# A change to a kernel

A Trainium2 kernel in raw Bass. Each change is traced through the code before it is run; then its result is given, and at the end why.

## The inputs

From the reference program:

~~~python
D_MODEL = 1024
BATCH = 1
SEQ = 512
DEPTH = 2
GRID_W = 64
CTX_LEN = 256
N_MIXERS = 4
EPS = 1e-6
NEG_INF = -1e30
CHUNK = 64
HG_HEADS = 8
HG_DK = 128
HG_DV = D_MODEL // HG_HEADS
HG_IN = 3 * HG_HEADS * HG_DK + HG_HEADS * HG_DV + D_MODEL
SSM_D_INNER = 2 * D_MODEL
SSM_HEADDIM = 64
SSM_HEADS = SSM_D_INNER // SSM_HEADDIM
SSM_GROUPS = 4
SSM_STATE = 128
SSM_CONV = 5
SSM_CONV_DIM = SSM_D_INNER + 2 * SSM_GROUPS * SSM_STATE
SSM_IN_DIM = SSM_D_INNER + SSM_CONV_DIM + 2 * SSM_HEADS
POOL_WINDOWS = (2, 4, 8, 16)
POOL_GROUP = D_MODEL // len(POOL_WINDOWS)
ATT_HEAD_DIM = 64
ATT_Q_HEADS = D_MODEL // ATT_HEAD_DIM
ATT_KV_HEADS = 4
ATT_WINDOW = 128
ATT_BLOCK = 128
ROPE_THETA = 10000.0
FFN_HIDDEN = -(-8 * D_MODEL // (3 * 256)) * 256
N_OCC = tuple((DEPTH - m + N_MIXERS - 1) // N_MIXERS for m in range(N_MIXERS))
kernel_name = "hybrid_interleaved_dit_prefix_ctx"
~~~

The reference program's inputs, by name, type and shape:

~~~text
x: float32 [1, 512, 1024]
c: float32 [1, 1024]
ctx: float32 [1, 256, 1024]
c_ctx: float32 [1024]
ada_w: float32 [2, 1024, 6144]
ada_b: float32 [2, 6144]
norm_w: float32 [2, 2, 1024]
ffn_w_in: float32 [2, 1024, 5632]
ffn_w_out: float32 [2, 2816, 1024]
final_norm_w: float32 [1024]
hg_w_in: float32 [1, 1024, 5120]
hg_lb: float32 [2, 3, 1024]
hg_norm_w: float32 [1, 128]
hg_w_out: float32 [1, 1024, 1024]
ssm_w_in: float32 [1, 1024, 5184]
ssm_conv_w: float32 [1, 5, 3072]
ssm_conv_b: float32 [1, 3072]
ssm_dt_bias: float32 [1, 2, 32]
ssm_a_log: float32 [1, 2, 32]
ssm_d: float32 [1, 32]
ssm_norm_w: float32 [1, 2048]
ssm_w_out: float32 [1, 2048, 1024]
pool_w: float32 [0, 4, 256, 256]
pool_scale: float32 [0, 1024]
att_w_qkv: float32 [0, 1024, 1536]
att_sink: float32 [0, 16]
att_w_out: float32 [0, 1024, 1024]
~~~

## The kernel

This version passes the check below. Parts that the changes do not touch are left out, as marked.

~~~python
from contextlib import ExitStack
import concourse.bass as bass
from concourse import mybir
F32 = mybir.dt.float32
F32R = mybir.dt.float32r
BF16 = mybir.dt.bfloat16
I32 = mybir.dt.int32
ALU = mybir.AluOpType
ACT = mybir.ActivationFunctionType
P = 128
D = 1024
KT = D // P
NLAT, NCTX = 512, 256
T = NLAT + NCTX
NBLK = T // P
LBLK = NLAT // P
EPS = 1e-6
SEGS = ((0, NLAT), (NLAT, NCTX))
HEADS = 8
CH = 64
NCH = T // CH
# ... lines 22 to 25 left out
FFN = 2816
FH = FFN // P // 2
DI = 2048
GROUPS = 4
HPG = 8
HP = 64
NH = GROUPS * HPG
# ... lines 33 to 39 left out
PAN_HG = 0
PAN_HGO = PAN_HG + 5 * HEADS
PAN_F0 = PAN_HGO + KT
PAN_DT = PAN_F0 + 2 * (2 * FH + KT)
PAN_SS = PAN_DT + 1
PAN_SO = PAN_SS + 10 * GROUPS
PAN_F1 = PAN_SO + 2 * KT
# ... lines 47 to 52 stand in the diff
        self.c, self.half = c, half
    def __add__(self, n):
        return At(self.c + n, self.half)
    @property
    def slot(self):
        return self.c % 2
    @property
    def turn(self):
        return self.half + self.c // 2
    @property
    def n(self):
        return self.half * 2 + self.c
# ... lines 65 to 71 stand in the diff
            dt = dt[0] if dt else F32
            n = 2 if dt == BF16 else 4
            for d in shape[1:]:
# ... lines 75 to 86 stand in the diff
            *[(f"w{w}{i}", (P, FH, P), F32R) for i in (0, 1) for w in ("hi", "lo")],
            ("hhi", (P, KT, T), F32R), ("hlo", (P, KT, T), F32R))
    W = 4 * T
    N = limit - 4 * W
# ... lines 91 to 109 stand in the diff
        ("wx0", (P, GW)), ("wx1", (P, GW)), ("st0", (P, GW)), ("st1", (P, GW)),
        ("sc0", (P, GW)), ("sc1", (P, GW)), ("yb", (P, GT, NLAT)), ("ytm", (P, LBLK, GW)))
    run(R, ("ofin", (P, LBLK, D)))
    return m
def program(nc, x, c, ctx_x, c_ctx, ada_w, ada_b, norm_w, ffn_w_in, ffn_w_out, final_norm_w, hg_w_in, hg_lb,
            hg_norm_w, hg_w_out, ssm_w_in, ssm_conv_w, ssm_conv_b, ssm_dt_bias, ssm_a_log, ssm_d, ssm_norm_w,
            ssm_w_out, out):
    with ExitStack() as ctx:
        m = memory(nc)
        G = ctx.enter_context(nc.psum_tensor("G", [P, 2, 1024], F32))
        S = ctx.enter_context(nc.psum_tensor("S", [P, 4, 512], F32))
        Gq = G[:, :, :].rearrange("p s (h n) -> p (s h) n", h=2)
        Sf = S[:, :, :].rearrange("p b n -> p (b n)")
        PAIR = (Sf[:, 0:1024], Sf[:, 1024:2048])
# ... lines 124 to 131 stand in the diff
            dskin negz halo dtv dts pdt dtT negm xt eq xp tap conv ytr stc sm em cbs mm yo yd xw ds dsm ymc ym2
            ytt ya yz ysq yr ynorm yh yl fn ft fo ps""".split()
        s = {n: ctx.enter_context(nc.semaphore("s_" + n)) for n in names}
        took = (s["took0"], s["took1"])
        raw, whi, wlo = ([m[f"{n}{i}"] for i in (0, 1)] for n in ("raw", "whi", "wlo"))
        sq, hn = ([m[f"{n}{i}"] for i in (0, 1)] for n in ("sq", "hn"))
        ident, ones = m["ident"], m["ones"]
# ... lines 139 to 142 left out
        def block(ap, b):
            return ap[:, b * P:(b + 1) * P]
# ... lines 145 to 147 left out
        def load_panel(sp, pn, src, kt):
            if pn.past(2):
                sp.wait_ge(s["lo"], pn.n - 1)
            sp.dma_start(raw[pn.slot][:, 0:kt, :], src).then_inc(s[f"raw{pn.slot}"], 16)
        def split_hi(act, pn, kt):
            act.wait_ge(s[f"raw{pn.slot}"], (pn.turn + 1) * 16)
            if pn.past(2):
                act.wait_ge(s["pan"], pn.n - 1)
            act.activation(whi[pn.slot][:, 0:kt, :], raw[pn.slot][:, 0:kt, :], ACT.Copy).then_inc(s["hi"], 1)
        def split_lo(dve, pn, kt):
# ... lines 158 to 164 stand in the diff
            for k in range(kt):
                if need is not None:
                    need(k)
                for i, (w, r) in enumerate(((whi, rhi), (whi, rlo), (wlo, rhi))):
                    for t0, n in segs:
                        ins = pe.matmul(G[:, tl.slot, t0:t0 + n], w[pn.slot][:, k, :],
# ... lines 171 to 177 stand in the diff
            nt = segs[-1][0] + segs[-1][1]
            for j in range(KT):
                ready(act, j)
                if 8 * N + j >= 2:
                    act.wait_ge(s["sqd"], 8 * N + j - 1)
                act.activation(sq[j % 2][:, 0:nt], xt[:, j, 0:nt], ACT.Square).then_inc(s["sq"], 1)
        def norm_act(act, xt, N, segs, ready, l, i):
            squares_act(act, xt, N, segs, ready)
            for j in range(KT):
                act.wait_ge(s["hn"], 8 * N + j + 1)
                for g, (t0, n) in enumerate(segs):
                    ins = act.activation(m["hhi"][:, j, t0:t0 + n], hn[j % 2][:, t0:t0 + n], ACT.Identity,
                                         bias=mod(l, 3 * i, j, g))
                ins.then_inc(s["hhi"], 1)
        def norm_pe(pe, N, K, nb):
            for j in range(KT):
                pe.wait_ge(s["sq"], 8 * N + j + 1)
# ... lines 195 to 199 left out
        def spread_pe(pe, K, nb, to):
            pe.wait_ge(s["rstd"], K + 1)
            for b in range(nb):
                ins = pe.matmul(block(to, b), m["rstd"][:, b:b + 1].to_broadcast([P, P]), ident[:, :],
                                start=True, stop=True)
            ins.then_inc(s["rbc"], 1)
        def mean_dve(dve, nb, n):
            dve.tensor_scalar(m["stat"][:, 0:nb], S[:, 0, 0:nb], 1.0 / n, EPS, ALU.mult, ALU.add)\
               .then_inc(s["stat"], 1)
        def rsqrt_pool(pool, K, nb):
# ... lines 210 to 215 stand in the diff
            dve.wait_ge(s["rbc"], K + 1)
            def scaled(j):
                if j >= 2:
                    dve.wait_ge(s["hlo"], 8 * N + j - 1)
                for g, (t0, n) in enumerate(segs):
# ... lines 221 to 224 left out
            def low(j):
                dve.wait_ge(s["hhi"], 8 * N + j + 1)
                for g, (t0, n) in enumerate(segs):
                    ins = dve.scalar_tensor_tensor(m["hlo"][:, j, t0:t0 + n], hn[j % 2][:, t0:t0 + n],
                                                   mod(l, 3 * i, j, g), f32(m["hhi"][:, j, t0:t0 + n]),
                                                   ALU.add, ALU.subtract)
                ins.then_inc(s["hlo"], 1)
# ... lines 232 to 236 left out
        def h_need(pe, N):
            return lambda k: pe.wait_ge(s["hlo"], 8 * N + k + 1)
        def tile_ready(base):
            def ready(eng, j):
                tl = base + j
                eng.wait_ge(took[tl.slot], tl.turn + 1)
            return ready
        def x_loaded(eng, j):
            eng.wait_ge(s["x"], NBLK * 2)
        heads = HEADS
        th, lf, cum, kr, qr, qe, kd, gs, sin, gl, att, kdtm, mask = (
# ... lines 248 to 265 left out
        def hg_tensor_scan(pe, hp, h, step):
            pair = PAIR[(step - 1) % 2]
            bank = 2 * ((step - 1) % 2)
            if step == 1:
                pe.wait_ge(s["og0"], h + 1)
                v = hp + 4
                pe.wait_ge(took[v.slot], v.turn + 1)
# ... lines 273 to 281 left out
            elif step == 4:
# ... lines 283 to 285 left out
                for d in (0, 1):
                    for c in range(NCH):
                        col, kc, qc = (NBLK * d + c // 2) * CH, chunks(kr[d][:, :])[:, c, :], chunks(qr[d][:, :])[:, c, :]
# ... lines 289 to 326 left out
            ins.then_inc(s["step"], 1)
        STEPS_AFTER = {0: (1,), 1: (2, 3), 2: (4, 5, 6), 3: (7, 8), 4: (9, 10)}
        def hg_tensor(pe, hg, hn_, hp, h, pn_par, ps_par):
            for j in range(5):
# ... lines 331 to 337 stand in the diff
        def step_done(eng, h, step):
            eng.wait_ge(s["step"], 9 * h + step)
        def hg_scalar(act, hg, hn_, hp, h, pn_par, ps_par):
            for j in range(5):
                if hg is not None:
                    pn = hg + j
# ... lines 344 to 349 left out
                if hg is not None:
                    tile = G[:, pn.slot, 0:T]
                    if j == 0:
                        if h is not None:
                            act.wait_ge(s["qk"], hn_)
                        ins = act.activation(m["qs"][:, :], tile, ACT.Silu)
                    elif j == 1:
                        ins = act.activation(gs[pn_par][:, :], tile, ACT.Silu)
                    elif j in (2, 3):
# ... lines 359 to 364 stand in the diff
                            act.wait_ge(s["sig"], 4 * hn_ + d + 1)
                            act.activation(lf[d][:, :], lf[d][:, :], ACT.Ln, bias=m["lb"][:, d, bass.ds(hn_, 1)],
                                           scale=m["oml"][:, d, bass.ds(hn_, 1)]).then_inc(s["lf"], 1)
                    if j == 4:
                        for d in (0, 1):
                            act.wait_ge(s["dif"], 4 * hn_ + 2 * d + 1)
# ... lines 371 to 373 left out
                            act.wait_ge(s["dif"], 4 * hn_ + 2 * d + 2)
                            act.activation(kd[d][:, :], kd[d][:, :], ACT.Exp, scale=-1.0)
                            act.wait_ge(s["eq"], 2 * hn_ + d + 1)
                            act.activation(kr[d][:, :], kr[d][:, :], ACT.Exp, scale=-1.0).then_inc(s["ex"], 1)
                if h is not None and j == 0:
                    step_done(act, h, 1)
                    act.activation(m["vtm"][:, :, :].rearrange("p b n -> p (b n)"), PAIR[0][:, 0:T],
                                   ACT.Copy).then_inc(s["vtm"], 1)
                if h is not None and j == 1:
                    for d in (0, 1):
                        step_done(act, h, 2 + d)
                        act.activation(kdtm[d][:, :, :].rearrange("p b n -> p (b n)"),
                                       PAIR[1 - d][:, 0:T], ACT.Copy).then_inc(s["kdtm"], 1)
        def states(dve, h, step):
            bank = 2 * ((step - 1) % 2)
            for d, cc, bk, pos in ds_place(step - 5, step - 5):
# ... lines 390 to 394 left out
                else:
                    dve.wait_ge(own, 11 * h + i)
                    dve.scalar_tensor_tensor(to, sin[d][:, cc, :], gl[d][:, cc:cc + 1], new,
                                             ALU.mult, ALU.add).then_inc(own, 1)
        def hg_vector(dve, hg, hn_, hp, h, pn_par, ps_par):
            for j in range(5):
# ... lines 401 to 432 left out
                if hg is not None and j == 3:
                    for d in (0, 1):
                        tl = hg + 2 + d
                        dve.wait_ge(took[tl.slot], tl.turn + 1)
                        dve.tensor_scalar(lf[d][:, :], th[d][:, :], 0.5, 0.5, ALU.mult, ALU.add)\
                            .then_inc(s["sig"], 1)
                    for d in (0, 1):
                        dve.wait_ge(s["sig"], 4 * hn_ + d + 1)
                        dve.tensor_scalar(th[d][:, :], th[d][:, :], -0.5, 0.5, ALU.mult, ALU.add)\
                            .then_inc(s["sig"], 1)
                if hg is not None and j == 4:
                    for d in (0, 1):
                        back = slice(None, None, -1 if d else 1)
                        dve.wait_ge(s["lf"], 2 * hn_ + d + 1)
                        dve.tensor_tensor_scan(cum[d][:, back], m["segm"][:, :], lf[d][:, back], 0.0,
                                               ALU.mult, ALU.add).then_inc(s["cum"], 1)
                    for d in (0, 1):
                        dve.wait_ge(s["cum"], 2 * hn_ + d + 1)
# ... lines 451 to 453 left out
                if h is not None and j == 4:
# ... lines 455 to 457 left out
                    dve.scalar_tensor_tensor(m["osb"][:, :], m["osb"][:, :], m["colA"][:, COL_GN:COL_GN + 1],
                                             PAIR[1][:, 0:T], ALU.mult, ALU.mult).then_inc(s["og0"], 1)
                    dve.wait_ge(s["og0"], h + 2)
                    dve.tensor_tensor(m["og"][:, bass.ds(h, 1), :].rearrange("p a t -> p (a t)"),
                                      m["osb"][:, :], gs[ps_par][:, :], ALU.mult).then_inc(s["og"], 1)
# ... lines 463 to 472 left out
        def ffn_loop(eng, gate_up, down, l):
            for hf in (0, 1):
                pn, tl = ffn_at(l, hf)
# ... lines 476 to 479 left out
                pn, tl = pn + 2 * FH, tl + 2 * FH
                with eng.Fori(0, KT // 2 - 1) as i:
                    for u in (0, 1):
                        down(At(pn.c + u, i), At(tl.c + u, i), i * 2 + u, FH, hf)
                for j in (KT - 2, KT - 1):
                    ahead = KT if (l, hf) != (1, 1) else None
                    down(pn + j, tl + j, j, ahead, hf)
# ... lines 487 to 496 stand in the diff
            ffn_loop(pe, gate_up, down, l)
        def ffn_scalar(act, l, segs):
# ... lines 499 to 505 stand in the diff
                act.activation(m["mhi"][:, bass.ds(i, 1), 0:nt].rearrange("p a t -> p (a t)"),
                               m["mid0"][:, 0:nt], ACT.Copy).then_inc(s["mhi"], 1)
            def down(pn, tl, j, ahead, hf):
                if ahead:
                    split_hi(act, pn + 2, ahead)
            ffn_loop(act, gate_up, down, l)
        def ffn_vector(dve, l, segs):
            nt = segs[-1][0] + segs[-1][1]
            def gate_up(pn, tl, i, cnt, ahead, hf):
                split_lo(dve, pn + 2, ahead)
# ... lines 516 to 521 stand in the diff
                dve.tensor_tensor(m["mlo"][:, bass.ds(i, 1), 0:nt].rearrange("p a t -> p (a t)"),
                                  m["mid0"][:, 0:nt],
                                  f32(m["mhi"][:, bass.ds(i, 1), 0:nt]).rearrange("p a t -> p (a t)"),
                                  ALU.subtract).then_inc(s["mlo"], 1)
                dve.wait_ge(s["mlo"], cnt + 1)
            def down(pn, tl, j, ahead, hf):
# ... lines 528 to 533 left out
        def add_gated(dve, tl, j, l, part, segs):
            for g, (t0, n) in enumerate(segs):
                xj = m["x1"][:, bass.ds(j, 1), t0:t0 + n].rearrange("p a t -> p (a t)")
                gate = m["mods"][:, l, bass.ds(j + part * KT, 1), g:g + 1].rearrange("p a b -> p (a b)")
                ins = dve.scalar_tensor_tensor(xj, G[:, tl.slot, t0:t0 + n], gate, xj, ALU.mult, ALU.add)
            ins.then_inc(took[tl.slot], 1)
        def ffn_sync(sp, l):
            w_in, w_out = ffn_w_in[l], ffn_w_out[l]
# ... lines 542 to 559 stand in the diff
                if n.past(2):
                    sp.wait_ge(s["modev"], n.n - 1)
                sp.dma_start(ada[n.slot][:, :, :],
                             ada_w[l][:, bass.ds(cc * 512, 512)].rearrange("(k p) n -> p k n", p=P))\
                    .then_inc(s[f"slab{n.slot}"], 16)
            slabs(sp, one)
        def slab_tensor(pe):
            def one(n, l, cc):
                pe.wait_ge(s[f"slab{n.slot}"], (n.turn + 1) * 16)
                if n.past(2):
                    pe.wait_ge(s["modev"], n.n - 1)
                for sub in range(4):
                    for k in range(KT):
                        ins = pe.matmul(S[:, n.slot, 2 * sub:2 * sub + 2],
                                        ada[n.slot][:, k, sub * P:(sub + 1) * P], m["csil"][:, k, :],
                                        start=(k == 0), stop=(k == KT - 1))
                ins.then_inc(s["ada"], 1)
            slabs(pe, one)
        def slab_vector(dve):
            def one(n, l, cc):
                dve.wait_ge(s["ada"], n.n + 1)
                bias = m["colB"][:, bass.ds(cc * 4 + l * 48, 4)].rearrange("p (t a) -> p t a", a=1)
                dve.tensor_tensor(m["mods"][:, l, bass.ds(cc * 4, 4), :],
# ... lines 583 to 588 stand in the diff
        CONV_N = T + CONV_W // 2
        PANELS = [("z", i) for i in range(GT)] + [("b", 0), ("c", 0)] + [("x", i) for i in range(GT)]
        CONV_TILES = (DI + 2 * GROUPS * P) // P
        def ss_cols(kind, i, g):
# ... lines 593 to 603 left out
        def dt_scalar(act):
            act.wait_ge(s["parked1"], 16)
# ... lines 606 to 608 left out
            act.activation(zt[0:2 * NH, 0:T], G[P - 2 * NH:P, pn.slot, 0:T], ACT.Copy).then_inc(took[pn.slot], 1)
            act.wait_ge(s["small"], 64)
            act.activation(m["aneg"][:, 1:2], m["aneg"][:, 0:1], ACT.Exp).then_inc(s["dts"], 1)
            act.wait_ge(s["dtv"], 1)
            act.activation(e[0:2 * NH, 0:T], za[0:2 * NH, 0:T], ACT.Abs).then_inc(s["dts"], 1)
            act.wait_ge(s["dts"], 2)
            act.activation(zt[0:2 * NH, 0:T], e[0:2 * NH, 0:T], ACT.Exp, scale=-1.0).then_inc(s["dts"], 1)
            act.wait_ge(s["dts"], 3)
            act.activation(ln[0:2 * NH, 0:T], zt[0:2 * NH, 0:T], ACT.Ln, bias=1.0).then_inc(s["dts"], 1)
            act.wait_ge(s["dtv"], DT_D)
            act.activation(zt[0:2 * NH, 0:T], za[0:2 * NH, 0:T], ACT.Exp, scale=-1.0).then_inc(s["dts"], 1)
# ... lines 620 to 626 left out
            act.activation(m["dec"][:, :, :].rearrange("p b h -> p (b h)"),
                           PAIR[1][:, NBLK * 2 * NH:2 * NBLK * 2 * NH], ACT.Exp).then_inc(s["dtT"], 1)
        DT_D = 17
        def dt_vector(dve):
# ... lines 631 to 636 left out
            dve.wait_ge(s["parked1"], 16)
# ... lines 638 to 640 left out
            dve.wait_ge(took[pn.slot], pn.turn + 1)
            dve.wait_ge(s["small"], 64)
# ... lines 643 to 677 left out
            dve.tensor_tensor(zt, zt, den, ALU.mult).then_inc(s["ynorm"], 1)
# ... lines 679 to 693 left out
        def ss_scalar(act, ss, g, q):
            def silu(ci, gg):
# ... lines 696 to 699 left out
                act.activation(to[:, NLAT:T], m["acc"][:, NLAT + 2:T + 2], ACT.Silu).then_inc(s["conv"], 1)
            for j, (kind, i) in enumerate(PANELS):
                if ss is not None:
                    pn = ss + j
                    split_hi(act, pn + 2, KT)
                    if kind == "z":
                        act.activation(m["z"][:, bass.ds(g % 2, 1), i, :].rearrange("p a t -> p (a t)"),
                                       G[:, pn.slot, 0:NLAT], ACT.Silu).then_inc(took[pn.slot], 1)
                    else:
# ... lines 709 to 711 left out
                        act.activation(xp[:, 4 + NLAT:4 + T], G[:, pn.slot, NLAT:T], ACT.Copy)\
                            .then_inc(took[pn.slot], 1)
# ... lines 714 to 717 left out
                if ss is not None and kind != "z":
                    if ci:
                        act.wait_ge(s["conv"], 6 * g + ci)
                    act.wait_ge(took[pn.slot], pn.turn + 1)
                    ct = conv_tile(kind, i, g)
                    act.activation(m["acc"][:, :], xp[:, 0:T + 2], ACT.Identity,
                                   bias=m["colA"][:, bass.ds(ct + COL_CB, 1)],
                                   scale=m["colC"][:, bass.ds(ct, 1)]).then_inc(s["xp"], 1)
# ... lines 726 to 743 left out
                if 4 <= j < 8:
                    for hh in (2 * (j - 4), 2 * (j - 4) + 1):
# ... lines 746 to 749 left out
                        for d in (0, 1):
                            for b in range(LBLK):
                                ins = act.activation(block(m[f"e{d}{r}"][:, :], b), block(S[:, d, :], b), ACT.Exp,
                                                     bias=m["ncumT"][:, b, bass.ds(q * HPG + (d * NH + hh), 1)])
# ... lines 754 to 779 left out
                        ins = dve.tensor_copy(m["sel"][:, d * HPG:(d + 1) * HPG],
                                              ident[0:2 * NH, bass.ds(q * HPG + d * NH, HPG)])
# ... lines 782 to 854 left out
                        ins = dve.scalar_tensor_tensor(yb, yb, m["colA"][:, bass.ds(q * GT + (COL_SN + i_), 1)],
                                                       S[:, 1, :], ALU.mult, ALU.mult)
                    ins.then_inc(s["ynorm"], 1)
        def ss_tensor(pe, ss, g, q):
            for j, (kind, i) in enumerate(PANELS):
# ... lines 860 to 879 left out
                if j in (2, 3):
# ... lines 881 to 885 left out
                    for k in range(NBLK):
# ... lines 887 to 895 left out
                        if k < NBLK - 1:
# ... lines 897 to 901 left out
                            pe.matmul(S[:, k % 2, :], m["btm"][:, b, :], m[f"wx{k % 2}"][:, :],
                                      start=True, stop=True).then_inc(s["ds"], 1)
# ... lines 904 to 910 left out
                if j == 8:
                    pe.wait_ge(s["ym2"], HPG * q + HPG)
# ... lines 913 to 926 left out
        def heads_seg(pe, q, hh):
# ... lines 928 to 930 left out
            else:
                pe.wait_ge(s["em"], HPG * q + hh)
# ... lines 933 to 937 left out
        def heads_y(pe, q, hh):
            r = hh % 2
            pe.wait_ge(s["mm"], 2 * (HPG * q + hh) + 2)
            if hh < 2:
                pe.wait_ge(s["ymc"], 12 * q + 12)
            else:
                pe.wait_ge(s["ym2"], HPG * q + hh - 1)
# ... lines 945 to 961 left out
        def l1_sync(sp):
# ... lines 963 to 972 left out
            for b in range(LBLK):
                sp.wait_ge(s["fo"], KT)
                sp.dma_start(out[0, b * P:(b + 1) * P, :], m["ofin"][:, b, :]).then_inc(s["outd"], 16)
            sp.wait_ge(s["outd"], 16 * LBLK)
        def l1_pool(pool):
            for j in (KT - 2, KT - 1):
                tile_ready(ffn_at(0, 1)[1] + 2 * FH)(pool, j)
            pool.dma_start(x_park, m["x1"][:, :, 0:NLAT]).then_inc(s["parked1"], 16)
            rsqrt_pool(pool, K2, NBLK)
            pool.wait_ge(s["parked1"], 16)
            for d in (0, 1):
                pool.dma_start(m["dtb"][d * NH:(d + 1) * NH, 0:1], ssm_dt_bias[0, d].rearrange("(h a) -> h a", a=1))\
                    .then_inc(s["small"], 16)
                pool.dma_start(m["aneg"][d * NH:(d + 1) * NH, 0:1], ssm_a_log[0, d].rearrange("(h a) -> h a", a=1))\
                    .then_inc(s["small"], 16)
            pool.dma_start(m["dall"][:, :], ssm_d.to_broadcast([P, NH])).then_inc(s["yout"], 16)
            pool.wait_ge(s["yout"], 16)
            for q in (0, 1):
                pool.tensor_copy(m["dsk"][q * HP:(q + 1) * HP, :], m["dall"][q * HP:(q + 1) * HP, q::2])\
                    .then_inc(s["dskin"], 1)
# ... lines 993 to 998 stand in the diff
                v = m[f"neg{d}"][:, :].rearrange("p (b t) -> p b t", t=P)
                pool.affine_select(out=v, in_=v, compare_op=ALU.is_ge, fill=-1e30, base=0,
                                   pattern=[[0, LBLK], [1 - 2 * d, P]], channel_multiplier=2 * d - 1)\
                    .then_inc(s["negm"], 1)
# ... lines 1003 to 1006 left out
            for g in range(GROUPS):
                rsqrt_pool(pool, K2 + 1 + g, LBLK)
                pool.wait_ge(s["ynorm"], g + 2)
                pool.dma_start(y_park[g], m["yb"][:, :, :]).then_inc(s["yout"], 16)
            pool.wait_ge(s["yout"], 16 * GROUPS + 16)
            pool.dma_start(m["x1"][:, :, 0:NLAT], x_park).then_inc(s["back1"], 16)
            for k in range(2 * KT):
                if k >= 2:
                    pool.wait_ge(s["yl"], k - 1)
                pool.dma_start(yin[k % 2][:, 0:NLAT], y_park[k // GT, :, k % GT, :]).then_inc(s[f"yin{k % 2}"], 16)
            rsqrt_pool(pool, K2 + 1 + GROUPS, LBLK)
            rsqrt_pool(pool, K2 + 2 + GROUPS, LBLK)
        def l1_scalar(act):
# ... lines 1020 to 1024 left out
            for k in range(2 * KT):
                act.wait_ge(s[f"yin{k % 2}"], 16 * (k // 2 + 1))
                act.activation(ymid_hi[:, k, :], yin[k % 2][:, 0:NLAT], ACT.Copy).then_inc(s["yh"], 1)
            so_pairs(act, lambda pn, tl, j, half: split_hi(act, pn + 2, KT))
            norm_act(act, m["x1"], 3, LAT, tile_ready(At(TIL_SO)), 1, 1)
            ffn_scalar(act, 1, LAT)
            squares_act(act, m["x1"], 4, LAT, tile_ready(ffn_at(1, 1)[1] + 2 * FH))
            for j in range(KT):
                act.wait_ge(s["ft"], j + 1)
# ... lines 1034 to 1039 stand in the diff
            for k in range(2 * KT):
                dve.wait_ge(s["yh"], k + 1)
                dve.tensor_tensor(ymid_lo[:, k, :], yin[k % 2][:, 0:NLAT], f32(ymid_hi[:, k, :]), ALU.subtract)\
                    .then_inc(s["yl"], 1)
            dve.wait_ge(s["back1"], 16)
            def so(pn, tl, j, half):
                split_lo(dve, pn + 2, KT)
# ... lines 1047 to 1052 stand in the diff
            mean_dve(dve, LBLK, D)
            dve.wait_ge(s["rbc"], K2 + 3 + GROUPS)
            for j in range(KT):
                if j >= 2:
                    dve.wait_ge(s["ft"], j - 1)
                dve.scalar_tensor_tensor(hn[j % 2][:, 0:NLAT], m["x1"][:, j, 0:NLAT],
                                         m["colA"][:, COL_FIN + j:COL_FIN + j + 1], PAIR[1][:, 0:NLAT],
                                         ALU.mult, ALU.mult).then_inc(s["fn"], 1)
        def l1_tensor(pe):
# ... lines 1062 to 1064 left out
            def so(pn, tl, j, half):
                product(pe, pn, tl, ymid_hi, ymid_lo, KT, LAT, k_base=half * KT, first=(half == 0),
                        last=(half == 1), need=lambda k: pe.wait_ge(s["yl"], half * KT + k + 1))
# ... lines 1068 to 1080 left out
        def _(sp):
            rows = ((m["rowA"], COL_NORM, norm_w.rearrange("l i (j p) -> (l i j) p", p=P)),
# ... lines 1083 to 1091 left out
            for to, r0, src in rows:
                sp.dma_start(to[r0:r0 + src.shape[0], :], src).then_inc(s["rows"], 16)
            for b in range(NBLK):
                src = x[0] if b < LBLK else ctx_x[0]
                b0 = b if b < LBLK else b - LBLK
                sp.dma_start(m["xin"][:, b, :], src[b0 * P:(b0 + 1) * P, :]).then_inc(s["xin"], 16)
            slab_sync(sp)
            def hg_loads(hg, hn_, hp, h, pn_par, ps_par):
# ... lines 1100 to 1109 stand in the diff
        def _(pool):
            n = [0]
            def link(ins):
                n[0] += 1
                ins.then_inc(s["ps"], 1)
                pool.wait_ge(s["ps"], n[0])
            link(pool.memset(ident[:, :], 0.0))
            pool.affine_select(out=ident[:, :], in_=ident[:, :], compare_op=ALU.not_equal, fill=1.0, base=0,
                               pattern=[[-1, P]], channel_multiplier=1).then_inc(s["ident"], 1)
            pool.wait_ge(s["ident"], 1)
            link(pool.memset(ones[:, :], 1.0))
            link(pool.memset(m["mhalf"][:, :], -0.5))
            link(pool.memset(m["segm"][:, :], 1.0))
            link(pool.memset(chunks(m["segm"][:, :])[:, :, 0:1], 0.0))
            for d in (0, 1):
                link(pool.memset(mask[d][:, :, :], 1.0))
                for o in (0, CH):
# ... lines 1127 to 1134 stand in the diff
            for h in range(HEADS):
                rsqrt_pool(pool, h + 1, NBLK)
            pool.wait_ge(s["og"], HEADS)
            pool.wait_ge(s["parked0"], 16)
            pool.dma_start(m["x1"][:, :, :], x_park0).then_inc(s["back0"], 16)
            rsqrt_pool(pool, HEADS + 1, NBLK)
            l1_pool(pool)
        @block_.scalar
        def _(act):
            act.wait_ge(s["cols"], 1)
            for i, col in ((0, COL_C), (1, COL_CC)):
                ins = act.activation(m["csil"][:, :, i], m["colA"][:, col:col + KT], ACT.Silu)
            ins.then_inc(s["csil"], 1)
            act.wait_ge(s["tdve"], 3)
            act.activation(m["lbe"][:, :, :, :], m["lbe"][:, :, :, :], ACT.Exp).then_inc(s["lbs"], 1)
# ... lines 1150 to 1153 left out
            act.wait_ge(s["og"], HEADS)
            for j in range(HEADS):
                act.activation(m["hhi"][:, j, :], m["og"][:, j, :], ACT.Copy).then_inc(s["osp_hi"], 1)
# ... lines 1157 to 1163 left out
        def _(dve):
            n = [0]
            def link(ins):
                n[0] += 1
                ins.then_inc(s["tdve"], 1)
                dve.wait_ge(s["tdve"], n[0])
            dve.wait_ge(s["tpe"], 1)
            dve.tensor_copy(m["colA"][:, :], S[:, 2, 0:97]).then_inc(s["cols"], 1)
            dve.tensor_copy(m["colB"][:, :], S[:, 2, 128:224])
            dve.tensor_copy(m["colC"][:, :], S[:, 2, 256:376])
            dve.tensor_copy(m["colD"][:, :, :, :].rearrange("p d r h -> p (d r h)"), S[:, 2, 384:432])\
                .then_inc(s["cols"], 1)
            dve.wait_ge(s["cols"], 2)
# ... lines 1177 to 1187 left out
            dve.wait_ge(s["lbs"], 1)
            link(dve.tensor_tensor(lbt[:, :, :], lbe[:, :, 0, :], lbe[:, :, 1, :], ALU.add))
            link(dve.tensor_tensor(lbt[:, :, :], lbt[:, :, :], lbe[:, :, 2, :], ALU.add))
            link(dve.reciprocal(lbt[:, :, :], lbt[:, :, :]))
# ... lines 1192 to 1214 stand in the diff
                dve.wait_ge(s["osp_hi"], j + 1)
                dve.tensor_tensor(m["hlo"][:, j, :], m["og"][:, j, :], f32(m["hhi"][:, j, :]), ALU.subtract)\
                    .then_inc(s["osp_lo"], 1)
            dve.wait_ge(s["back0"], 16)
# ... lines 1219 to 1225 stand in the diff
        @block_.tensor
        def _(pe):
            pe.wait_ge(s["ident"], 1)
            pe.wait_ge(s["rows"], 160)
            for name, n, at in (("rowA", 97, 0), ("rowB", 96, 128), ("rowC", 120, 256), ("rowD", 48, 384)):
                ins = pe.transpose(S[:, 2, at:at + n], m[name][:, :], ident[0:n, 0:n])
            ins.then_inc(s["tpe"], 1)
            pe.wait_ge(s["xin"], 16 * NBLK)
            for u in range(2 * NBLK):
                b, q = u // 2, u % 2
                if u >= 4:
                    pe.wait_ge(s["x"], u - 3)
                for j in range(4):
                    ins = pe.transpose(Gq[:, u % 4, j * P:(j + 1) * P],
                                       m["xin"][:, b, (4 * q + j) * P:(4 * q + j + 1) * P], ident[:, :])
# ... lines 1241 to 1255 stand in the diff
_INS = ["x", "c", "ctx", "c_ctx", "ada_w", "ada_b", "norm_w", "ffn_w_in", "ffn_w_out", "final_norm_w", "hg_w_in",
        "hg_lb", "hg_norm_w", "hg_w_out", "ssm_w_in", "ssm_conv_w", "ssm_conv_b", "ssm_dt_bias", "ssm_a_log",
        "ssm_d", "ssm_norm_w", "ssm_w_out"]
def kernel(**inputs):
# ... lines 1260 to 1272 left out
~~~

## The check

Each version is built for the chip and then run in the instruction-level simulator with its race detector on. The run must end, and the outputs must be finite and agree with the reference within bounds. A version can fail by a data race, a semaphore race, a deadlock, NaN or inf, wrong values, a read of memory that it has not written, or a refusal by the build. The simulator fills memory that was never written with NaN and refuses most reads of bytes that still belong to an earlier tile. The race detector takes semaphore waits and drains, with what follows from them, as order. Queue order serves between TensorE's matmuls and transposes, except in the row-tile case below; on another engine it does not order a compute instruction's write after an earlier compute instruction's read, whatever the distance. It also counts as data races, when nothing orders them, two engines on one PSUM bank and 32-partition quadrant, reads included; two matmuls from different row tiles of one tiling mode into one bank and quadrant; and two Pool instructions in which different Q7 cores both read or both write the same 16 partitions, the cores being counted from each operand's start partition. A wait on an engine's compute instruction covers its earlier compute instructions. Most reads of SBUF or PSUM bytes last written under another tensor's name are refused, padding included.

## Change 1, to the kernel above

~~~diff
--- before.py
+++ after.py
@@ -47,6 +47,12 @@
 PAN_END = PAN_F1 + 2 * (2 * FH + KT)
 TIL_SO = PAN_SO
 TIL_F1 = TIL_SO + KT
+SLAB = 2 * P
+FIRST_SLABS = 2 * D // 512
+SL_HG = 0
+SL_HGO = SL_HG + 2 * HEADS
+SL_F0 = SL_HGO + KT // 2
+assert SLAB * SL_HGO == 4 * D and (SL_F0 - SL_HGO + 2 * (FH - 1)) * SLAB == 6 * D
 COL_NORM, COL_FIN, COL_C, COL_CC, COL_SN, COL_CB, COL_GN = 0, 32, 40, 48, 56, 72, 96
 class At:
     def __init__(self, c, half=0):
@@ -65,7 +71,7 @@
     def past(self, k):
         return not isinstance(self.half, int) or self.n >= k
 def memory(nc):
-    m = {}
+    m, m_at = {}, {}
     base, limit = 16512, 229344
     def run(at, *items):
         for name, shape, *dt in items:
@@ -75,12 +81,13 @@
                 n *= d
             end = at + (n + 31) // 32 * 32
             assert end <= limit, (name, end)
+            m_at[name] = at
             m[name] = nc.alloc_sbuf_tensor_at(name, list(shape), dt, offset=at)
             at = end
         return at
     R = run(base,
-            ("ident", (P, P)), ("identb", (P, P), BF16), ("ones", (P, 1)), ("mhalf", (P, 8)), ("carry", (P, 1)),
-            ("colA", (P, 97)), ("colC", (P, 120)), ("mods", (P, 2, 48, 2)), ("afac", (P, 2, 2, KT, 2)),
+            ("ident", (P, P)), ("ones", (P, 1)), ("mhalf", (P, 8)), ("carry", (P, 1)), ("csil", (P, KT, 2)),
+            ("colA", (P, 97)), ("colB", (P, 96)), ("colC", (P, 120)), ("mods", (P, 2, 48, 2)), ("afac", (P, 2, 2, KT, 2)),
             ("stat", (P, 8)), ("rstd", (P, 8)), ("lb", (P, 2, HEADS)), ("oml", (P, 2, HEADS)),
             ("segm", (P, T)), ("mask0", (P, NBLK, CH), I32), ("mask1", (P, NBLK, CH), I32),
             *[(f"raw{i}", (P, FH, P)) for i in (0, 1)],
@@ -91,19 +98,22 @@
     run(N, *[(f"{n}{i}", (P, T)) for n in ("sq", "hn") for i in (0, 1)])
     assert run(R, ("x0", (P, KT, T)), ("xin", (P, NBLK, D)), ("ada0", (P, KT, 512)), ("ada1", (P, KT, 512)),
                ("rowA", (97, P)), ("rowB", (96, P)), ("rowC", (120, P)), ("rowD", (48, P)),
-               ("colB", (P, 96)), ("colD", (P, 2, 3, HEADS)), ("csil", (P, KT, 2)),
+               ("colD", (P, 2, 3, HEADS)),
                ("lbt", (P, 2, HEADS)), ("lbe", (P, 2, 3, HEADS))) <= N
     run(R, ("og", (P, HEADS, T)),
         *[(f"{n}{d}", (P, T)) for n in ("kr", "qr", "qe", "kd", "th", "lf", "cum", "gs") for d in (0, 1)],
         *[(n, (P, T)) for n in ("qs", "vT", "osb", "osq")],
         *[(n, (P, NBLK, P)) for n in ("vtm", "kdtm0", "kdtm1")],
         *[(n, (P, NBLK, CH)) for n in ("att0", "att1", "attS")],
-        *[(f"sin{d}", (P, NCH, P)) for d in (0, 1)], *[(f"gl{d}", (P, NCH)) for d in (0, 1)])
+        *[(f"sin{d}", (P, NCH, P)) for d in (0, 1)], *[(f"gl{d}", (P, NCH)) for d in (0, 1)],
+        ("adaw", (P, KT, SLAB)))
+    at_raw = m_at["raw0"] + 4 * KT * P
+    run(at_raw, ("mrow0", (2, SLAB)))
     assert run(R, ("mhi", (P, FH, T), F32R), ("x1", (P, KT, T)), ("mlo", (P, FH, T), F32R),
-               ("act0", (P, T)), ("act1", (P, T)), ("mid0", (P, T)), ("mid1", (P, T))) <= N
+               ("act0", (P, T)), ("act1", (P, T)), ("mid0", (P, T)), ("mid1", (P, T)), ("mrow1", (2, SLAB))) <= N
     run(R, *[(n, (2 * NH, NBLK)) for n in ("cl", "dtb", "aneg")], ("dt", (2 * NH, T)), ("cumS", (2 * NH, T)),
         *[(n, (P, NBLK, 2 * NH)) for n in ("ncumT", "dtT", "wT", "ecT", "dec")],
-        ("sel", (2 * NH, 2 * HPG)), ("neg0", (P, NLAT), BF16), ("neg1", (P, NLAT), BF16), ("dsk", (P, NH // 2)), ("dall", (P, NH)),
+        ("sel", (2 * NH, 2 * HPG)), ("identb", (P, P), BF16), ("neg0", (P, NLAT), BF16), ("neg1", (P, NLAT), BF16), ("dsk", (P, NH // 2)), ("dall", (P, NH)),
         ("z", (P, 2, GT, NLAT)), ("xpad0", (P, T + 8)), ("xpad1", (P, T + 8)), ("acc", (P, T + 2)),
         ("bfm", (P, T)), ("cfm", (P, T)), ("xfm", (P, GT, T)), ("btm", (P, NBLK, P)), ("xtm", (P, NBLK, GW)),
         ("cb", (P, NLAT)), *[(f"e{d}{i}", (P, NLAT)) for d in (0, 1) for i in (0, 1)],
@@ -124,8 +134,8 @@
         x_park = nc.dram_tensor("x_park", (P, KT, NLAT), F32, kind="Internal").ap()
         x_park0 = nc.dram_tensor("x_park0", (P, KT, T), F32, kind="Internal").ap()
         y_park = nc.dram_tensor("y_park", (GROUPS, P, GT, NLAT), F32, kind="Internal").ap()
-        names = """rows xin slab0 slab1 raw0 raw1 small parked0 back0 parked1 back1 yout yin0 yin1 outd
-            ident const cols tpe tdve ada modev modl afac csil lbs hi lo pan took0 took1
+        names = """rows xin adain slab0 slab1 raw0 raw1 small parked0 back0 parked1 back1 yout yin0 yin1 outd
+            ident cols tpe tdve ada modev modl afac csil lbs hi lo pan took0 took1
             x sq sqd stat rstd rbc hn hhi hlo rused
             sig lf cum dif ex kd qk vtm kdtm step cp att sf sb osq og0 og osp_hi osp_lo
             act mid mhi mlo
@@ -158,7 +168,8 @@
             dve.wait_ge(s["hi"], pn.n + 1)
             dve.tensor_tensor(wlo[pn.slot][:, 0:kt, :], raw[pn.slot][:, 0:kt, :],
                               f32(whi[pn.slot][:, 0:kt, :]), ALU.subtract).then_inc(s["lo"], 1)
-        def product(pe, pn, tl, rhi, rlo, kt, segs, k_base=0, first=True, last=True, need=None):
+        def product(pe, pn, tl, rhi, rlo, kt, segs, k_base=0, first=True, last=True, need=None,
+                    tail=None):
             pe.wait_ge(s["lo"], pn.n + 1)
             if first and tl.past(2):
                 pe.wait_ge(took[tl.slot], tl.turn)
@@ -171,7 +182,37 @@
                                         r[:, k_base + k, t0:t0 + n],
                                         start=(first and k == 0 and i == 0),
                                         stop=(last and k == kt - 1 and i == 2))
+            if tail is not None:
+                ins = tail(tl)
             ins.then_inc(s["pan"], 1)
+        def slab_load(sp, a, l, col, before, norms=1):
+            sp.wait_ge(s["hlo"], 8 * norms)
+            if before is not None:
+                sp.wait_ge(s["pan"], before.n + 1)
+            sp.dma_start(m["adaw"][:, :, :], ada_w[l][:, bass.ds(col, SLAB)].rearrange("(k p) n -> p k n", p=P))\
+                .then_inc(s["adain"], 16)
+        def slab_rows(pe, a):
+            def tail(tl):
+                pe.wait_ge(s["adain"], a * 16 + 16)
+                for k in range(KT):
+                    ins = pe.matmul(G[0:2, tl.slot, T:T + SLAB], m["csil"][:, k, :], m["adaw"][:, k, :],
+                                    start=(k == 0), stop=(k == KT - 1))
+                return ins
+            return tail
+        def slab_turn(pe, row):
+            def tail(tl):
+                prev = tl + (-1)
+                pe.wait_ge(took[prev.slot], prev.turn + 1)
+                for b in (0, 1):
+                    ins = pe.transpose(G[:, tl.slot, T + 2 * b:T + 2 * b + 2], block(row[:, :], b), ident[0:2, 0:2])
+                return ins
+            return tail
+        def mods_at(l, t):
+            return m["mods"][:, l, bass.ds(t, 2), :]
+        def slab_out(dve, tl, l, t):
+            bias = m["colB"][:, bass.ds(t + l * 48, 2)].rearrange("p (t a) -> p t a", a=1)
+            return dve.tensor_tensor(mods_at(l, t), G[:, tl.slot, T:T + 4].rearrange("p (t a) -> p t a", a=2),
+                                     bias.to_broadcast([P, 2, 2]), ALU.add)
         def done(eng, pn):
             eng.wait_ge(s["pan"], pn.n + 1)
         def squares_act(act, xt, N, segs, ready):
@@ -210,6 +251,11 @@
             pool.wait_ge(s["stat"], K + 1)
             pool.tensor_tensor(m["rstd"][:, 0:nb], m["stat"][:, 0:nb], m["mhalf"][:, 0:nb], ALU.pow)\
                 .then_inc(s["rstd"], 1)
+        def factors(dve, l, i):
+            w = m["colA"][:, (l * 2 + i) * KT:(l * 2 + i + 1) * KT].rearrange("p (t a) -> p t a", a=1)
+            dve.scalar_tensor_tensor(m["afac"][:, l, i, :, :], m["mods"][:, l, (3 * i + 1) * KT:(3 * i + 2) * KT, :],
+                                     1.0, w.to_broadcast([P, KT, 2]), ALU.add, ALU.mult).then_inc(s["afac"], 1)
+            dve.wait_ge(s["afac"], 2 * l + i + 1)
         def norm_dve(dve, xt, N, K, segs, l, i):
             dve.wait_ge(s["sqd"], 8 * (N + 1))
             mean_dve(dve, (segs[-1][0] + segs[-1][1]) // P, D)
@@ -331,7 +377,9 @@
                 if hg is not None:
                     pn = hg + j
                     product(pe, pn, pn, m["hhi"], m["hlo"], KT, SEGS,
-                            need=h_need(pe, 0) if h is None and j == 0 else None)
+                            need=h_need(pe, 0) if h is None and j == 0 else None,
+                            tail=slab_rows(pe, hn_ * 2 + j // 2) if j in (0, 2) else
+                            slab_turn(pe, m["mrow0"]) if j in (1, 3) else None)
                 if h is not None:
                     for step in STEPS_AFTER[j]:
                         hg_tensor_scan(pe, hp, h, step)
@@ -359,6 +407,14 @@
                         ins = act.activation(th[j - 2][:, :], tile, ACT.Tanh, scale=0.5)
                     else:
                         ins = act.activation(m["vT"][:, :], tile, ACT.Copy)
+                    if j in (0, 2):
+                        ins = act.activation(m["mrow0"][:, :], G[0:2, pn.slot, T:T + SLAB], ACT.Copy)
+                    elif j in (1, 3):
+                        for b in (0, 1):
+                            t = hn_ * 4 + ((j - 1) + b)
+                            ins = act.activation(m["mods"][:, 0, bass.ds(t + 2 * KT, 1), :].rearrange("p a c -> p (a c)"),
+                                                 G[:, pn.slot, T + 2 * b:T + 2 * b + 2], ACT.Identity,
+                                                 bias=m["colB"][:, bass.ds(t + 2 * KT, 1)])
                     ins.then_inc(took[pn.slot], 1)
                     if j == 3:
                         for d in (0, 1):
@@ -487,10 +543,13 @@
         def ffn_tensor(pe, l, segs):
             def gate_up(pn, tl, i, cnt, ahead, hf):
                 norm = 1 + 2 * l
-                first = isinstance(i, int)
+                peeled = isinstance(i, int)
                 need = h_need(pe, norm) if hf == 0 else None
-                product(pe, pn, tl, m["hhi"], m["hlo"], KT, segs, need=need)
-                product(pe, pn + 1, tl + 1, m["hhi"], m["hlo"], KT, segs)
+                slab = l == 0 and not peeled
+                product(pe, pn, tl, m["hhi"], m["hlo"], KT, segs, need=need,
+                        tail=slab_rows(pe, i + (SL_F0 + hf * (FH - 1))) if slab else None)
+                product(pe, pn + 1, tl + 1, m["hhi"], m["hlo"], KT, segs,
+                        tail=slab_turn(pe, m["mrow1"]) if slab else None)
             def down(pn, tl, j, ahead, hf):
                 product(pe, pn, tl, m["mhi"], m["mlo"], FH, segs,
                         need=lambda k: pe.wait_ge(s["mlo"], (2 * l + hf) * FH + k + 1))
@@ -499,7 +558,10 @@
             nt = segs[-1][0] + segs[-1][1]
             def gate_up(pn, tl, i, cnt, ahead, hf):
                 split_hi(act, pn + 2, ahead)
-                act.activation(m["act0"][:, 0:nt], G[:, tl.slot, 0:nt], ACT.Silu).then_inc(took[tl.slot], 1)
+                ins = act.activation(m["act0"][:, 0:nt], G[:, tl.slot, 0:nt], ACT.Silu)
+                if l == 0 and not isinstance(i, int):
+                    ins = act.activation(m["mrow1"][:, :], G[0:2, tl.slot, T:T + SLAB], ACT.Copy)
+                ins.then_inc(took[tl.slot], 1)
                 split_hi(act, pn + 3, ahead)
                 up = tl + 1
                 act.wait_ge(took[up.slot], up.turn + 1)
@@ -516,6 +578,8 @@
                 split_lo(dve, pn + 3, ahead)
                 up = tl + 1
                 dve.wait_ge(took[tl.slot], tl.turn + 1)
+                if l == 0 and not isinstance(i, int):
+                    slab_out(dve, up, 1, i * 2 + 2 * (SL_F0 - SL_HGO + hf * (FH - 1)))
                 dve.tensor_tensor(m["mid0"][:, 0:nt], m["act0"][:, 0:nt], G[:, up.slot, 0:nt], ALU.mult)\
                     .then_inc(took[up.slot], 1)
                 dve.wait_ge(s["mhi"], cnt + 1)
@@ -542,18 +606,15 @@
             def gate_up(pn, tl, i, cnt, ahead, hf):
                 load_panel(sp, pn, cols_of(w_in, i * P + hf * FH * P), KT)
                 load_panel(sp, pn + 1, cols_of(w_in, i * P + (FFN + hf * FH * P)), KT)
+                if l == 0 and not isinstance(i, int):
+                    a = i + (SL_F0 + hf * (FH - 1))
+                    slab_load(sp, a, 1, i * SLAB + (SL_F0 - SL_HGO + hf * (FH - 1)) * SLAB, pn + (-2), norms=2)
             def down(pn, tl, j, ahead, hf):
                 load_panel(sp, pn, cols_of(w_out[hf * FH * P:(hf + 1) * FH * P, :], j * P), FH)
             ffn_loop(sp, gate_up, down, l)
         def slabs(eng, one):
-            for u in (0, 1):
-                one(At(u), 0, u)
-            with eng.Fori(1, 6) as i:
-                for u in (0, 1):
-                    one(At(u, i), 0, i * 2 + u)
-            with eng.Fori(0, 6) as i:
-                for u in (0, 1):
-                    one(At(12 + u, i), 1, i * 2 + u)
+            for n in range(FIRST_SLABS):
+                one(At(n), 0, n)
         ada = (m["ada0"], m["ada1"])
         def slab_sync(sp):
             def one(n, l, cc):
@@ -583,6 +644,7 @@
                                   S[:, n.slot, 0:8].rearrange("p (t a) -> p t a", a=2),
                                   bias.to_broadcast([P, 4, 2]), ALU.add).then_inc(s["modev"], 1)
             slabs(dve, one)
+        N_CONST = 11
         LAT = SEGS[:1]
         N2, K2 = 2, HEADS + 2
         xpad = (m["xpad0"], m["xpad1"])
@@ -993,6 +1055,7 @@
                 pool.wait_ge(s["dskin"], q + 1)
             pool.memset(chunks(m["segm"][:, :])[:, 1::2, 0:1], 1.0).then_inc(s["negm"], 1)
             pool.wait_ge(s["hlo"], 8 * (N2 + 1))
+            pool.tensor_copy(m["identb"][:, :], ident[:, :])
             for d in (0, 1):
                 pool.memset(m[f"neg{d}"][:, :], 0.0).then_inc(s["negz"], 1)
                 pool.wait_ge(s["negz"], d + 1)
@@ -1034,6 +1097,7 @@
                 act.activation(m["ofin"][:, :, j * P:(j + 1) * P],
                                Gq[:, j % 4, :].rearrange("p (b f) -> p b f", f=P), ACT.Copy).then_inc(s["fo"], 1)
         def l1_vector(dve):
+            factors(dve, 1, 0)
             norm_dve(dve, m["x1"], N2, K2, SEGS, 1, 0)
             dt_vector(dve)
             ss_all(dve, lambda *a: ss_vector(dve, *a))
@@ -1047,6 +1111,7 @@
                 if half:
                     add_gated(dve, tl, j, 1, 2, LAT)
             so_pairs(dve, so)
+            factors(dve, 1, 1)
             norm_dve(dve, m["x1"], 3, K2 + 1 + GROUPS, LAT, 1, 1)
             ffn_vector(dve, 1, LAT)
             dve.wait_ge(s["sqd"], 8 * 5)
@@ -1100,10 +1165,16 @@
                 if hg is not None:
                     for j, off in enumerate(HG_OFF):
                         load_panel(sp, hg + j, cols_of(hg_w_in[0], hn_ * P + off), KT)
+                        if j == 1:
+                            slab_load(sp, hn_ * 2, 0, hn_ * (2 * SLAB) + 2 * D,
+                                      None if h is None else hp + 2)
+                        if j == 4:
+                            slab_load(sp, hn_ * 2 + 1, 0, hn_ * (2 * SLAB) + (2 * D + SLAB), hg)
             hg_all(sp, hg_loads)
             with sp.Fori(0, KT // 2) as i:
                 for u in (0, 1):
                     load_panel(sp, At(PAN_HGO + u, i), cols_of(hg_w_out[0], i * 2 * P + u * P), KT)
+                slab_load(sp, i + SL_HGO, 1, i * SLAB, At(PAN_HGO - 2, i))
             ffn_sync(sp, 0)
             l1_sync(sp)
         @block_.gpsimd
@@ -1127,8 +1198,7 @@
                     link(pool.affine_select(out=mask[d][o:o + CH, :, :], in_=mask[d][o:o + CH, :, :],
                                             compare_op=ALU.is_ge, fill=0.0, base=0,
                                             pattern=[[0, NBLK], [1 - 2 * d, CH]], channel_multiplier=2 * d - 1))
-            pool.tensor_copy(m["identb"][:, :], ident[:, :]).then_inc(s["const"], 1)
-            pool.wait_ge(s["const"], 1)
+            assert n[0] == N_CONST
             rsqrt_pool(pool, 0, NBLK)
             pool.wait_ge(s["x"], NBLK * 2)
             pool.dma_start(x_park0, m["x0"][:, :, :]).then_inc(s["parked0"], 16)
@@ -1192,23 +1262,16 @@
             link(dve.tensor_tensor(m["lb"][:, :, :], lbe[:, :, 0, :], lbt[:, :, :], ALU.mult))
             link(dve.tensor_scalar(m["oml"][:, :, :], m["lb"][:, :, :], -1.0, 1.0, ALU.mult, ALU.add))
             slab_vector(dve)
-            dve.wait_ge(s["modev"], 24)
-            for l in (0, 1):
-                for i in (0, 1):
-                    w = m["colA"][:, (l * 2 + i) * KT:(l * 2 + i + 1) * KT].rearrange("p (t a) -> p t a", a=1)
-                    ins = dve.scalar_tensor_tensor(m["afac"][:, l, i, :, :],
-                                                   m["mods"][:, l, (3 * i + 1) * KT:(3 * i + 2) * KT, :], 1.0,
-                                                   w.to_broadcast([P, KT, 2]), ALU.add, ALU.mult)
-            ins.then_inc(s["afac"], 1)
+            dve.wait_ge(s["modev"], FIRST_SLABS)
+            factors(dve, 0, 0)
             split_lo(dve, At(0), KT)
             split_lo(dve, At(1), KT)
-            dve.wait_ge(s["afac"], 1)
             norm_dve(dve, m["x0"], 0, 0, SEGS, 0, 0)
             for d in (0, 1):
                 ins = dve.memset(att[d][:, :, :], 0.0)
             ins.then_inc(s["og0"], 1)
             dve.wait_ge(s["og0"], 1)
-            dve.wait_ge(s["const"], 1)
+            dve.wait_ge(s["ps"], N_CONST)
             dve.wait_ge(s["parked0"], 16)
             hg_all(dve, lambda *a: hg_vector(dve, *a))
             for j in range(HEADS):
@@ -1219,7 +1282,13 @@
             with dve.Fori(0, KT // 2) as i:
                 for u in (0, 1):
                     split_lo(dve, At(PAN_HGO + 2 + u, i), KT)
-                    add_gated(dve, At(PAN_HGO + u, i), i * 2 + u, 0, 2, SEGS)
+                    tl = At(PAN_HGO + u, i)
+                    if u:
+                        slab_out(dve, tl, 1, i * 2)
+                    else:
+                        dve.tensor_copy(m["mrow0"][:, :], G[0:2, tl.slot, T:T + SLAB])
+                    add_gated(dve, tl, i * 2 + u, 0, 2, SEGS)
+            factors(dve, 0, 1)
             norm_dve(dve, m["x1"], 1, HEADS + 1, SEGS, 0, 1)
             ffn_vector(dve, 0, SEGS)
             l1_vector(dve)
@@ -1241,15 +1310,16 @@
                 ins.then_inc(s["xt"], 1)
             pe.wait_ge(s["csil"], 1)
             slab_tensor(pe)
-            pe.wait_ge(s["const"], 1)
-            pe.wait_ge(s["modev"], 24)
+            pe.wait_ge(s["ps"], N_CONST)
+            pe.wait_ge(s["modev"], FIRST_SLABS)
             norm_pe(pe, 0, 0, NBLK)
             hg_all(pe, lambda *a: hg_tensor(pe, *a))
             with pe.Fori(0, KT // 2) as i:
                 for u in (0, 1):
                     pn = At(PAN_HGO + u, i)
                     product(pe, pn, pn, m["hhi"], m["hlo"], KT, SEGS,
-                            need=lambda k: pe.wait_ge(s["osp_lo"], k + 1))
+                            need=lambda k: pe.wait_ge(s["osp_lo"], k + 1),
+                            tail=slab_turn(pe, m["mrow0"]) if u else slab_rows(pe, i + SL_HGO))
             norm_pe(pe, 1, HEADS + 1, NBLK)
             ffn_tensor(pe, 0, SEGS)
             l1_tensor(pe)
~~~

### Trace

1. Hunks in order.
- Constants: SLAB=256, FIRST_SLABS=4, SL_HGO=16, SL_F0=20, one assert of two conditions.
- `memory`: `csil` and `colB` move into the base and `identb` into the layer-1 region. New are `adaw` [P,8,256], `mrow0` inside `raw0`, and `mrow1`.
- Semaphores: `adain` in, `const` out.
- `product` gets `tail`; helpers `slab_load`, `slab_rows`, `slab_turn`, `slab_out` and `factors` are new.
- HG tensor/scalar: tails in G columns 768:1024, ACT writes of `mrow0` and `mods`.
- FFN tensor/scalar/vector/sync: the same for layer 1 through `mrow1`.
- `slabs` shrinks to 4; N_CONST=11 replaces `const`.
- Layer 1: `identb` copied by Pool, `factors` twice. Sync: slab loads in HG and HGO. DVE and PE mains: HGO slab handling.

2. Coverage. Four 512-column slabs give layer-0 tiles 0..15, the first norm's shift and scale. HG: `hn_ * (2 * SLAB) + 2 * D` is tile 16+4hn; the second slab adds two. ACT writes `t + 2 * KT` with t=4hn+(j-1)+b: head 0 gives 16..19, head 3 gives 28..31, head 7 gives 44..47. Layer 1: HGO i=0..3 writes tiles 0..7. FFN has FH-1=10 looped trips per half: with i=0..9, tiles 8..27 and 28..47. The loop bounds at lines 476-479 are left out. The assert, 4+20=24 slabs, agrees with a loop from 0 and a peeled last trip.

3. Space, in bytes. The base holds 9312 of small tensors, 11264 raw, 22528 weights and 49152 hhi/hlo, so R=16512+92256=108768. N=229344-12288=217056. HG: 24576+49152+12288+9216+4608+12288+128+8192=120448, ending at 229216; 128 remain. FFN: 33792+24576+33792+12288+1024=105472, ending at 214240, below N. Layer 1 sums to 114880, ending at 223648. All fit.

4. Aliases of `adaw`. It starts at 221024, while sq1, hn0 and hn1 cover 220128..229344. Does a load overwrite live norm data? `sp.wait_ge(s["hlo"], 8 * norms)` gives 8 in HG and HGO, 16 in FFN. `low` increments `hlo` after `hhi`, so both readers of hn are past, and the statistics that scaled hn came after the squares were read. For norm 1, can ACT write sq1 while PE reads slab 19? PE reads it in panel HGO+6. The splits run two panels ahead, and the split of HGO+9 waits for HGO+7 done. ACT's exact loop there is left out, though DVE's `PAN_HGO + 2 + u` needs those splits. Norm 2 follows the FFN down tiles, later than the last slab. No fault is shown here.

5. `mrow0` sits at raw0+4096 and takes 1024 bytes. A KT panel uses bytes 0..4095; only an FH panel reaches it. FH panels start in FFN down, after the last `mrow0` transpose in HGO+7, and each FH load in slot 0 rewrites the bytes under `raw0`. FFN uses `mrow1`. That separation holds.

6. PSUM. Each G slot is 1024 fp32, two banks. The product fills 0:768, the tail 768:1024 in the second bank. `start=(k == 0)` clears bits in quadrant 0 of a bank whose product is finished; the PSUM page of the Trainium skill says bits are cleared, not data. So the sums stay. The tail precedes the `pan` increment, and readers act after pan. The two transposes fill 768:770 and 770:772, matching `(t a)` with a=2. ACT or DVE reads one slot while PE writes another, in other banks. The [2,128] transpose input and ident[0:2,0:2] fit.

7. `adain`. HG: slab 2hn is read at j=0 and 2hn+1 at j=2. The next load waits for `hg` and for `hp + 2` respectively, exactly those readers. HGO i waits for HGO-2+2i: i=0 waits for 38, past reader 37; i=3 waits for 44, the reader of slab 18. FFN waits for pn-2, the previous gate panel. One load is in flight at a time, so `a * 16 + 16` is exact: 16 at a=0, 336 at a=20, 640 at a=39.

8. Deadlock? In HG, PE at j=2 needs slab 2hn+1, queued behind raw load hg+4. That load waits for `lo` of hg+2, which the same product has already awaited. For j=1 PE waits for took of j=0; ACT's split of hg+2 needs panel hg done and raw hg+2 loaded. It then waits `qk` ≥ hn, previous-head work whose PE steps precede product hg. For j=3, ACT at j=2 needs panel hg+2 and raw hg+4, loaded ahead of the slab wait. FFN: panels F0 and F0+1 are loaded before the `hlo` 16 wait, so norm 1 can finish. HGO: DVE takes tile 0 after splitting HGO+2, whose load is queued before slab 1's wait. Lines 344-349 are left out; no cycle shows in print.

9. `mrow` reuse. ACT writes at j=2 after pan of j=2, behind the j=1 transposes on PE. DVE's HGO write follows split_lo(HGO+2), whose hi waited for HGO+0; its tail is included. `took` sits on a later instruction of the same engine, and a wait on it covers the copy. FFN: PE waits for took of the gate tile, which now sits on the `mrow1` copy.

10. `mods` and `afac`. DVE reads layer-0 gates and scales after many waits tied to ACT's took; ACT's own biases follow waits on `hn`. `slab_out` in FFN reads the up tile after split_lo(pn+3), whose hi waited for panel pn+1. Its results reach `factors(dve, 1, 0)` after further waits on other engines. `afac` counts 1,2,3,4 match the order (0,0),(0,1),(1,0),(1,1).

11. Constants. Links: 5, then 3 for each of two masks, total 11, so the assert holds and `ps` 11 covers ones and segm. `identb` is written by Pool before neg0/neg1 and their increments; a wait on negm covers it. The consumers' waits are left out. `colB` and `csil` are written under the same names, before use.

12. Layer-1 region growth. Its end was 223200, exactly hn0's start; it is now 223648, so `ytm` shares 448 bytes with hn0. Norm 2 precedes ytm and norm 3 follows it. Any use of hn0 as scratch inside the groups is in left-out lines; sq0 and sq1 were already under `ytm`. No printed conflict follows.

13. Weighing. No certain fault was found. The riskiest new access is the `adaw` DMA over sq1/hn, closed by the `hlo` waits and `pan` of the reader; next come the shifted `ytm` and the unseen waits of `identb`. The forecast is a pass, with residual risk of a race or a foreign-tile read.

Verdict before the run: it passes the check (chance of passing: 75 in 100).

### Result

The version passed the check.

## Why change 1 passed

A near version read memory that it had not written, or went out of bounds:

~~~text
RuntimeError: Attempt to read data for sbuf tensor csil_86 (id: 43) accessed memory that's potentially conflicting with
  - osq_109 (line 85, 
~~~

From that version to this one:

~~~diff
--- before.py
+++ after.py
@@ -87,5 +87,5 @@
         return at
     R = run(base,
-            ("ident", (P, P)), ("ones", (P, 1)), ("mhalf", (P, 8)), ("carry", (P, 1)),
+            ("ident", (P, P)), ("ones", (P, 1)), ("mhalf", (P, 8)), ("carry", (P, 1)), ("csil", (P, KT, 2)),
             ("colA", (P, 97)), ("colB", (P, 96)), ("colC", (P, 120)), ("mods", (P, 2, 48, 2)), ("afac", (P, 2, 2, KT, 2)),
             ("stat", (P, 8)), ("rstd", (P, 8)), ("lb", (P, 2, HEADS)), ("oml", (P, 2, HEADS)),
@@ -99,5 +99,5 @@
     assert run(R, ("x0", (P, KT, T)), ("xin", (P, NBLK, D)), ("ada0", (P, KT, 512)), ("ada1", (P, KT, 512)),
                ("rowA", (97, P)), ("rowB", (96, P)), ("rowC", (120, P)), ("rowD", (48, P)),
-               ("colD", (P, 2, 3, HEADS)), ("csil", (P, KT, 2)),
+               ("colD", (P, 2, 3, HEADS)),
                ("lbt", (P, 2, HEADS)), ("lbe", (P, 2, 3, HEADS))) <= N
     run(R, ("og", (P, HEADS, T)),
~~~

The easiest place to break was the lifetime of `csil`. Before the change only the startup slabs used it. Now `slab_rows` takes `m["csil"][:, k, :]` as the stationary operand in the HG, HGO and FFN phases.

In the near version `csil` still stood in the startup run, after `colD`, at R+84160 to R+84224. That comes from 49152 bytes of `x0` and `xin`, 32768 of `ada0` and `ada1`, 2048 of rows and 192 of `colD`. The HG run starts at the same R. Its `osq` covers R+82944 to R+86016, so the 64 bytes lie wholly inside it. The message names this pair: a read of `csil` that conflicts with `osq`. The deciding rule is the checker's: most reads of bytes last written under another tensor's name are refused, and this matmul operand's is one of them. The addresses come from the code.

In this version `("csil", (P, KT, 2))` stands in the base run, before R, and no later `run(R, ...)` reaches it. Its write by the Silu activations still precedes every use, through `pe.wait_ge(s["csil"], 1)`. `colB`, read as a bias by `slab_out` and by ACT, sits in the base for the same reason. In the old passing kernel `csil` could lie under `osq` because all 24 slabs ended before HG began.

On a chip. No chip run of this version is shown, and a pass in the simulator leaves that open.

The trace in hindsight. The forecast was right. The lifetime question was closed only by step 11's line that `colB` and `csil` are "written under the same names, before use". Step 1 noted the move into the base, but no step saw that the old place lay under `osq`. Step 7 is false in "the previous gate panel" on first trips: `pn + (-2)` is HGO+6, panel 46, in the first half and a down panel in the second. Panel 46 is the reader of slab 19, so the order holds. The space totals, 11 links and `adain` values recount correctly. Steps 2, 4, 8, 11 and 12 leaned on left-out lines. The pass settles, for the simulator, their doubts about FFN trips, the shifted `ytm` and the `identb` waits.

To carry over. When a change moves work from startup into later phases, list every operand that work still reads and check its byte range against each overlay run that starts at the same base.
